# A change to a kernel

A Trainium2 kernel in raw Bass. Each change is traced through the code before it is run; then its result is given, and at the end why.

## The inputs

From the reference program:

~~~python
D_MODEL = 1024
BATCH = 1
SEQ = 512
DEPTH = 1
CHUNK = 64
Q_BLOCK = 128
HEAD_DIM = 64
H_FOX = 8
H_CHK = 8
W_FOX = H_FOX * HEAD_DIM
W_CHK = H_CHK * HEAD_DIM
LEFT_CHUNKS = 8
MAX_REL = 128
N_REL = 2 * MAX_REL + 1
N_BRANCH = 2
D_FF = 4 * D_MODEL
EPS = 1e-6
NEG = -1e30
N_IN = 3 * W_FOX + H_FOX + 3 * W_CHK + N_BRANCH * D_MODEL
SPLITS = tuple(np.cumsum([W_FOX, W_FOX, W_FOX, H_FOX, W_CHK, W_CHK, W_CHK]).tolist())
DEPTH_2 = 2
N_EVEN = (DEPTH_2 + 1) // 2
N_ODD = DEPTH_2 // 2
DN_ALPHA = (2.0 * DEPTH_2) ** 0.25
DN_BETA = (8.0 * DEPTH_2) ** -0.25
LN_EPS = 1e-5
RMS_EPS = 1e-6
GLA_HEADS = 4
GLA_DK = 64
GLA_DV = 128
GLA_GATE_RANK = 16
GLA_TAU = 16.0
GLA_QK = GLA_HEADS * GLA_DK
GLA_V = GLA_HEADS * GLA_DV
GLA_SPLITS = (GLA_QK, GLA_QK, GLA_V, GLA_V, GLA_GATE_RANK)
GLA_IN = sum(GLA_SPLITS)
GLA_OFFSETS = tuple(int(o) for o in np.cumsum(GLA_SPLITS)[:-1])
RW_HEADS = 8
RW_N = 64
RW_W = RW_HEADS * RW_N
RW_DECAY_RANK = 64
RW_A_RANK = 64
RW_GATE_RANK = 160
def setup_inputs(seed=0):
    out = dict(first_inputs(seed))
    for name, value in second_inputs(seed + 1).items():
        if name != "x":
            out[name + "_2"] = value
    return out
def setup_inputs(seed=0):
    import zlib
    import numpy as np
    out = dict(_drawn_inputs(seed))
    spreads = {}
    factors = {'norm1': 7.732,
     'norm2': 3.188,
     'gla_gate_b_2': 7.721,
     'gla_norm_g_2': 8.0,
     'rwkv_w2_2': 2.979,
     'rwkv_a0_2': 8.0,
     'rwkv_k_k_2': 8.0,
     'rwkv_k_a_2': 8.0,
     'rwkv_r_k_2': 3.261,
     'rwkv_ln_g_2': 8.0,
     'rwkv_ln_b_2': 8.0,
     'mla_q_norm_g_2': 8.0,
     'mla_w_q_b_2': 3.131,
     'mla_kv_norm_g_2': 8.0}
    for name, (base, spread) in spreads.items():
        noise = np.random.default_rng([zlib.crc32(name.encode()), seed]).standard_normal(out[name].shape)
        drawn = base * np.exp(spread * noise) if base else spread * noise
        out[name] = __import__('jax').numpy.asarray(drawn.astype(out[name].dtype))
    for name, factor in factors.items():
        out[name] = (out[name] * factor).astype(out[name].dtype)
    return out
~~~

## The kernel

This version passes the check below. Parts that the changes do not touch are left out, as marked.

~~~python
import math
from contextlib import ExitStack
import numpy as np
import concourse.bass as bass
from concourse import mybir
F32 = mybir.dt.float32
F32R = mybir.dt.float32r
BF16 = mybir.dt.bfloat16
I32 = mybir.dt.int32
ACT = mybir.ActivationFunctionType
ALU = mybir.AluOpType
AX = mybir.AxisListType
P = 128
T = 512
D = 1024
KD = D // P
NT = T // P
# ... lines 18 to 22 left out
RNCH = T // RC
# ... lines 24 to 27 left out
DN_ALPHA = 4.0 ** 0.25
# ... lines 29 to 32 left out
    def __init__(self, sem):
        self.sem, self.base = sem, 0
    def at(self, n):
        return self.sem, n + self.base
class Chain:
    def __init__(self, eng, signal, before=0):
        self.eng, self.counter, self.before, self.n = eng, signal, before, 0
# ... lines 40 to 44 left out
    def __init__(self, nc, ctx):
        self.nc, self.ctx, self.counters, self.stage_no, self.named = nc, ctx, {}, 0, 0
    def sb(self, ctx, name, shape, dtype=F32, side="left"):
# ... lines 48 to 55 left out
    def sig(self, name):
        if name not in self.counters:
            self.counters[name] = Signal(self.ctx.enter_context(self.nc.semaphore(name)))
        return self.counters[name]
# ... lines 60 to 72 left out
    nc, ctx = core.nc, core.ctx
    core.x = core.sb(ctx, "x", [P, KD, T])
    core.ident = core.sb(ctx, "ident", [P, P])
    core.ones = core.sb(ctx, "ones", [P, 32])
    core.mean_ones = core.sb(ctx, "mean_ones", [P, P])
    core.head_ones = core.sb(ctx, "head_ones", [P, P])
    core.centre = core.sb(ctx, "centre", [P, P])
    core.head_ident = core.sb(ctx, "head_ident", [P, HD])
    core.chunk_mask = core.sb(ctx, "chunk_mask", [P, P], BF16)
    core.tri = core.sb(ctx, "tri", [P, 2, P])
    core.in_chunk = core.sb(ctx, "in_chunk", [P, CPT, HD])
    core.scan_keep = core.sb(ctx, "scan_keep", [P, T])
    core.pick_pair_head = core.sb(ctx, "pick_pair_head", [P, 4, P])
    core.of_own_half = core.sb(ctx, "of_own_half", [P, HD])
# ... lines 87 to 93 left out
    for layer in range(2):
        for half in range(2):
            vectors += [(f"ln_g{layer}{half}", A["ln_g_2"][layer, half]),
                        (f"ln_b{layer}{half}", A["ln_b_2"][layer, half])]
    places, at = [], 0
# ... lines 99 to 104 left out
    core.places, core.row_tiles = places, -(-at // P)
    core.vec = core.sb(ctx, "vec", [P, core.row_tiles * P])
    core.v = {name: core.vec[:, at:at + n] for name, _, at, n in places}
# ... lines 108 to 143 left out
    core.AH = core.sb(ctx, "act_hi", [P, KD, T], F32R)
    core.AL = core.sb(ctx, "act_lo", [P, KD, T], F32R)
class Span:
    def __init__(self, signal, n):
        self.sem, self.before = signal.sem, signal.base
        signal.base += n
    def at(self, n):
        return self.sem, n + self.before
class Load:
    def __init__(self, n, kt, pieces, width, room):
        self.n, self.kt, self.pieces, self.width, self.room = n, kt, pieces, width, room
class Part:
    def __init__(self, weights, g, n, load):
        self.weights, self.g, self.n, self.load = weights, g, n, load
        assert n <= KD * P
# ... lines 159 to 163 left out
    def __init__(self, weights, g, n, pair, which):
        super().__init__(weights, g, n, pair.loads[which in "cd"])
        self.pair, self.which = pair, which
    def raw_there(self):
        w, i = self.weights, self.pair.i
        first, second = (w.landed_at(load) for load in self.pair.loads)
        return {"a": [first], "b": [w.sums.at(4 * i + 2)], "c": [w.sums.at(4 * i + 4)], "d": [second]}[self.which]
    def sources(self):
        S, (_, (_, a22)) = self.pair.seven.S, self.pair.blocks()
        found = {"a": self.weights.raw_of(self.pair.loads[0])[:, 0:2 * T], "b": S[:, 0:2 * T], "c": S[:, 2 * T:4 * T],
                 "d": a22}[self.which]
        return [(slice(0, self.n), found)]
class Pair:
    def __init__(self, weights, i, loads):
        self.weights, self.i, self.loads = weights, i, loads
    def blocks(self):
        return [self.weights.halves_of(load, self.seven) for load in self.loads]
class Weights:
    LOADS = 3
    def __init__(self, core, ctx):
        self.parts, self.loads, self.pairs = [], [], 0
# ... lines 185 to 187 left out
        self.hi, self.lo, self.used = core.sig("w_hi_ready"), core.sig("w_lo_ready"), core.sig("w_used")
        self.sums, self.made = core.sig("w_sums"), core.sig("seven_made")
        self.kept, self.added = core.sig("seven_kept"), core.sig("seven_added")
# ... lines 191 to 195 left out
        load.before, self.users[room] = self.users.get(room), load
        self.loads.append(load)
        return load
    def add(self, kt, tiles, pieces, width=P):
# ... lines 200 to 207 left out
        pair = Pair(self, self.pairs, [self.add_load(kt, pieces, P, room) for pieces, room in zip((first, second), rooms)])
        pair.loads[1].pair = pair
        self.pairs += 1
        self.singles = -(-self.singles // self.LOADS) * self.LOADS
        pair.parts = [PairPart(self, len(self.parts) + n, T if which == "d" else 2 * T, pair, which)
                      for n, which in enumerate("abcd")]
        self.parts += pair.parts
        pair.loads[0].freed = [self.sums.at(4 * pair.i + 4), self.lo.at(pair.parts[0].g + 1)]
        pair.loads[1].freed = [self.lo.at(pair.parts[3].g + 1)]
# ... lines 217 to 237 left out
        for k0, kt, at, width, src in load.pieces:
# ... lines 239 to 245 left out
    def loads_before(self, e, n):
        n = min(n, len(self.loads))
        for i in range(self.issued, n):
# ... lines 249 to 254 stand in the diff
    def bind(self, operand, ready, epilogue):
        self.operand, self.ready, self.epilogue = operand, ready, epilogue
    def part(self, u):
        return self.parts[u // self.group]
    def starts(self, u, k):
        return self.part(u) if k == 0 and u % self.group == 0 else None
    def ends(self, u, k):
        last = u % self.group == self.group - 1 or u == self.tiles - 1
# ... lines 263 to 268 stand in the diff
    def __init__(self, weights, name, tiles, kt, pieces):
        self.name, self.tiles, self.kt, self.group = name, tiles, kt, 1
        self.pairs = [weights.add_pair(kt, pieces(u), pieces(u + 1)) for u in range(0, tiles, 2)]
        self.parts = [part for pair in self.pairs for part in pair.parts]
    def bind_seven(self, seven):
        self.seven = seven
        for pair in self.pairs:
            pair.seven = seven
    def starts(self, u, k):
        return None
# ... lines 279 to 282 left out
    def __init__(self, weights, name, kt, pieces):
        self.name, self.tiles, self.kt, self.group, self.parts = name, 1, kt, 1, []
        self.load = weights.add_load(kt, pieces, self.WIDTH, weights.LOADS + 1)
    def keep_weights(self, core, ctx):
        self.load.tile = core.sb(ctx, f"w32_{self.name}", [P, self.kt * self.WIDTH])
    def starts(self, u, k):
        return None
# ... lines 290 to 304 left out
class TokenJob(Job):
    def __init__(self, weights, name, kt, pieces, together=1):
        self.name, self.tiles, self.kt, self.group, self.together = name, NT, kt, NT, together
        self.parts = [weights.add(2, 1, pieces(k), T) for k in range(0, kt, 2)]
    def starts(self, u, k):
        return self.parts[k // 2] if u == 0 and k % 2 == 0 else None
    def ends(self, u, k):
        return self.parts[k // 2] if u == NT - 1 and k % 2 else None
    def factors(self, g, s, k):
        w_hi, w_lo = (w[:, k % 2 * T:k % 2 * T + T] for w in g.split_of(self.parts[k // 2]))
        hi, lo = (x[:, s.u * P:(s.u + 1) * P] for x in self.operand(s, k))
        return (hi, w_hi), (lo, w_hi), (hi, w_lo)
def columns(w, first, kt):
    view = w.rearrange("(k p) n -> p k n", p=P)
    return lambda u: [(0, kt, 0, P, view[:, :, first + u * P:first + u * P + P])]
WHOLE = slice(0, T)
HALVES = (slice(0, T // 2), slice(T // 2, T))
EDGE = 4
class Sub:
    def __init__(self, job, u, cols, group=1):
        self.job, self.u, self.cols, self.group = job, u, cols, group
        self.pair = job.pairs[u // 2] if isinstance(job, SevenJob) else None
        self.starts = [job.starts(u, k) if cols.start == 0 else None for k in range(job.kt)]
        self.ends = [job.ends(u, k) if cols.stop == T else None for k in range(job.kt)]
# ... lines 329 to 335 stand in the diff
        self.late = range(0)
        on_boundary(core, ctx, "w_gap", 512)
        self.w_hi = [core.sb(ctx, f"w_hi{r}", [P, KD * P], F32R) for r in range(self.SLOTS)]
        self.w_lo = [core.sb(ctx, f"w_lo{r}", [P, KD * P], F32R) for r in range(self.SLOTS)]
        self.first, self.end = jobs[0].parts[0].g, jobs[-1].parts[-1].g + 1
        self.subs = []
        tiles = [(j, u) for j in jobs for u in range(j.tiles)]
        starts = {j.name: next(n for n, tile in enumerate(tiles) if tile[0] is j) for j in jobs}
        starts["end"] = len(tiles)
        self.edges = {}
        n = 0
        while n < len(tiles):
            behind = next((name for name in norms if starts[name] == n + self.tail_of(name)), None)
            ahead = next((name for name in norms if starts[name] == n), None)
            if behind or ahead:
                self.edges[behind or ahead, "tail" if behind else "head"] = len(self.subs)
                edge = self.tail_of(behind) if behind else EDGE
                for h in range(2):
                    for i in range(edge):
                        group = 1 if behind else (EDGE, 2)[h] if i == 0 else 0 if i < (EDGE, 2)[h] else 1
                        self.subs.append(Sub(*tiles[n + i], HALVES[h], group))
# ... lines 357 to 373 stand in the diff
                four = [4 * (s.pair.i % 2) + i for i in range(4)]
                s.banks, s.befores = [self.bank[b] for b in four], [before.get(b) for b in four]
# ... lines 376 to 394 left out
            epilogue = s.job.epilogue
# ... lines 396 to 404 left out
        self.made, self.made_act = Span(core.sig("g_made_dve"), made), Span(core.sig("g_made_act"), made_act)
    def tail_of(self, name):
        return self.tails.get(name, EDGE)
    def start_of(self, job):
        return next(s.n for s in self.subs if s.job is job)
    def last_sub(self, job, u):
        return [s for s in self.subs if s.job is job and s.u == u][-1]
    def sub_of(self, job, u, half):
        return next(s for s in self.subs if s.job is job and s.u == u and s.cols in (WHOLE, HALVES[half]))
# ... lines 414 to 440 left out
        parts = self.weights.parts
# ... lines 442 to 447 left out
    def split_high(self, e, part):
        w = self.weights
        for there in part.raw_there():
            e.wait_ge(*there)
        if self.first + self.SLOTS <= part.g < self.end:
            e.wait_ge(*w.used.at(part.g - self.SLOTS + 1))
        for at, src in part.sources():
            last = e.activation(self.split_of(part)[0][:, at], src, ACT.Copy)
        last.then_inc(w.hi.sem, 1)
    def split_low(self, e, part):
        w = self.weights
        e.wait_ge(*w.hi.at(part.g + 1))
        w_hi, w_lo = self.split_of(part)
        for at, src in part.sources():
            last = e.tensor_tensor(w_lo[:, at], src, w_hi[:, at].bitcast(F32), ALU.subtract)
        last.then_inc(w.lo.sem, 1)
    def multiply(self, e, group, between):
        w = self.weights
        kt = group[0].job.kt
        for k in range(kt):
# ... lines 468 to 480 stand in the diff
                    last.then_inc(w.used.sem, 1)
                elif k == kt - 1:
                    last.then_inc(self.partial.sem, 1)
    def run(self, *hooks):
# ... lines 485 to 487 left out
        def _(e):
# ... lines 489 to 494 left out
        def _(e):
# ... lines 496 to 500 left out
        def _(e):
# ... lines 502 to 578 left out
    def scalar(self, e, a, b):
        return
# ... lines 581 to 597 left out
    def __init__(self, core, g, jobs, norm, high_at, low_at, sums_at, made_at, extra, extra_free, splits, free=None,
                 high_free=None):
        self.core, self.g, self.w, self.norm, self.splits, self.free = core, g, core.weights, norm, splits, free
        self.high_free = high_free
        self.subs = [s for s in g.subs if s.job in jobs and s.group]
        name = core.name_of_next
        self.hi, self.lo = (core.alias(name(f"t_{s}"), [P, 4, 4, T // 2], F32R, at) for s, at in
                            (("hi", high_at), ("lo", low_at)))
# ... lines 606 to 609 left out
        self.kept = core.alias(name("kept"), [P, T // 2], F32, made_at + 5 * T * 2)
        self.extra = [core.alias(name("w32"), [P, T], F32, at)[:, :] for at in extra]
        self.extra_free = extra_free
        self.whole, self.made = Span(core.sig("t_whole"), 8), Span(core.sig("t_made"), 16)
# ... lines 614 to 774 left out
    def there(self, g, s):
        return g.dve_of(s)
# ... lines 777 to 780 left out
    def __init__(self, dst, func=None, scale=1.0):
        self.dst, self.func, self.scale = dst, func or ACT.Copy, scale
    def there(self, g, s):
        return g.act_of(s)
    def emptied(self, g, s):
        return g.act_of(s)
    def scalar(self, e, g, s):
        e.wait_ge(*g.finished(s))
        e.activation(self.dst(s.u)[:, s.cols], s.acc, self.func, scale=self.scale).then_inc(g.act.sem, 1)
    def vector(self, e, g, s):
        return
class KeepSum(Epilogue):
    DVE_STEPS = (2, 2)
    def __init__(self, dst, home=0):
        self.dst, self.home = dst, home
    def scalar(self, e, g, s):
        e.wait_ge(*g.finished(s))
        e.activation(self.dst, s.acc[self.home:self.home + NarrowJob.WIDTH, :], ACT.Copy).then_inc(g.act.sem, 1)
# ... lines 799 to 807 left out
    def scalar(self, e, g, s):
        e.wait_ge(*g.finished(s))
        for j in range(2):
            last = e.activation(self.dst(2 * s.u + j)[0:HD, s.cols], s.acc[HD * j:HD * j + HD, :], ACT.Copy,
                                scale=self.scale)
        last.then_inc(g.act.sem, 1)
class KeepShifted(Epilogue):
    def __init__(self, dst, share, shift, first=0, order=(0,)):
        self.dst, self.share, self.shift, self.shifted, self.order = dst, share, shift, shift.shifted, order
        self.rest = shift.rest[:, first:first + share.shape[1]]
    def scalar(self, e, g, s):
        e.wait_ge(*g.finished(s))
        g.dve_through(e, s.n - 2)
        u = self.order[s.u]
        e.activation(self.shifted[:, s.n % 2, 1:T], s.acc[:, 0:T - 1], ACT.Identity, scale=self.share[:, u:u + 1])\
         .then_inc(g.act.sem, 1)
# ... lines 824 to 829 left out
class Shift(Hook):
    def __init__(self, core, ctx, shares, shifted):
        self.shares, self.shifted = shares, shifted
        self.rest = core.sb(ctx, "shift_rest", [P, sum(share.shape[1] for share in shares)])
        self.made = Span(core.sig("shift_made"), 1 + len(shares))
    def wait(self, e):
        e.wait_ge(*self.made.at(1 + len(self.shares)))
    def vector_after(self, e, n):
        if n == self.behind:
            e.memset(self.shifted[:, :, 0:1], 0.0).then_inc(self.made.sem, 1)
            at = 0
            for share in self.shares:
                rest = self.rest[:, at:at + share.shape[1]]
                e.tensor_scalar(rest, share, -1.0, 1.0, ALU.mult, ALU.add).then_inc(self.made.sem, 1)
# ... lines 844 to 855 stand in the diff
         .then_inc(g.dve.sem, 1)
class ReluSquared(Epilogue):
    DVE_STEPS, ACT_STEPS = (1, 1), 1
    def __init__(self, r, y, high, low):
        self.r, self.y, self.high, self.low = r, y, high, low
    def emptied(self, g, s):
        return g.made_act.at(s.made_act)
    def scalar(self, e, g, s):
# ... lines 864 to 866 left out
        e.activation(r, s.acc, ACT.Relu).then_inc(g.made_act.sem, 1)
# ... lines 868 to 880 left out
    def __init__(self, core, tiles, *places):
        super().__init__(*places)
        self.squared, self.placed = Span(core.sig("seven_square"), tiles), Span(core.sig("seven_low"), tiles // 2)
# ... lines 884 to 908 left out
    def __init__(self, gate, y, high, low):
        self.gate, self.y, self.high, self.low = gate, y, high, low
# ... lines 911 to 942 left out
    def __init__(self, core, pairs, *tiles):
        super().__init__(*tiles)
        self.placed = Span(core.sig("seven_low"), pairs)
    def scalar(self, e, g, s):
        if s.u % 2:
            return super().scalar(e, g, s)
        e.wait_ge(*g.finished(s))
        if s.u:
            e.wait_ge(*g.made.at(s.made))
        e.activation(self.gate_of(s), s.acc, ACT.Silu).then_inc(g.act.sem, 1)
# ... lines 953 to 971 left out
    def __init__(self, gates, y, high, low, gates_ready):
        self.gates, self.y, self.high, self.low, self.gates_ready = gates, y, high, low, gates_ready
    def emptied(self, g, s):
        return g.made.at(s.made - 1) if s.u % 2 else g.dve_of(s)
    def scalar(self, e, g, s):
        if s.u % 2:
            e.wait_ge(*g.made.at(s.made))
            e.activation(self.high(s.u // 2), self.gates[:, s.u // 2, :], ACT.Copy).then_inc(g.act.sem, 1)
# ... lines 980 to 996 left out
    def __init__(self, core, src, high, low, after=(-1,) * KD):
        self.src, self.high, self.low, self.after = src, high, low, after
        self.hi, self.lo = Span(core.sig("lead_hi"), len(after)), Span(core.sig("lead_lo"), len(after))
        self.free = [None] * len(after)
# ... lines 1001 to 1015 left out
    def __init__(self, core, tile, func, after):
        self.tile, self.func, self.after = tile, func, after
        self.done = Span(core.sig("through"), len(after))
# ... lines 1019 to 1025 left out
    def __init__(self, k, cols, h, after, before):
        self.k, self.cols, self.h, self.after, self.before = k, cols, h, after, before
# ... lines 1028 to 1329 left out
def behind(core, gemm, name, before, **kinds):
    tail = gemm.edges[name, "tail"]
# ... lines 1332 to 1338 stand in the diff
def rms_between(core, g, name, before, g_vec, in_place):
    tail, head, a, b, kinds = behind(core, g, name, before, g=g_vec, in_place=in_place, eps=1e-6)
    squares = [Square(k, WHOLE, 0, tail - EDGE + k, tail - EDGE + (k | 3) + 1.5) for k in range(EDGE)]
# ... lines 1342 to 1346 left out
def ln_between(core, g, name, before, layer, half):
    tail, head, a, b, kinds = behind(core, g, name, before, g=core.v[f"ln_g{layer}{half}"],
                                     b=core.v[f"ln_b{layer}{half}"], eps=1e-5)
# ... lines 1350 to 1356 stand in the diff
    EARLY, LATE = (0, 1), (2, 3)
# ... lines 1358 to 1673 left out
    def __init__(self, core, ctx):
        self.core, self.tile = core, core.sb(ctx, "wide_mask", [P, T], BF16)
        self.made = Span(core.sig("wide_mask"), 2)
# ... lines 1677 to 1684 left out
    def __init__(self, core, src, high, low, steps, free):
        self.src, self.high, self.low, self.steps, self.free = src, high, low, steps, free
        self.hi, self.lo = Span(core.sig("split_hi"), KD), Span(core.sig("split_lo"), KD)
# ... lines 1688 to 1718 left out
    def place(self, g, n):
        self.g, self.n = g, n
# ... lines 1721 to 1787 left out
class Rope(Hook):
    STEPS = 12
    def __init__(self, core, ctx, A, scratch_at, first):
# ... lines 1791 to 1799 left out
        self.loaded, self.marked = Span(core.sig("rope_loaded"), 32), Span(core.sig("rope_marked"), 2)
        self.made, self.table = Span(core.sig("rope_made"), self.STEPS + 1), Span(core.sig("rope_table"), 2)
    def add(self, x, swapped, there, behind, places, scale=1.0, part=slice(0, P)):
        n = len(self.tiles)
        counts = [Span(self.core.sig("rope_swapped"), 32), Span(self.core.sig("rope_turned"), 3 if behind is not None else 3 * NT),
                  Span(self.core.sig("rope_placed"), 16 * len(places))]
        self.tiles.append((x, swapped, there, behind, places, scale, counts, part))
        return n
    def add_again(self, x, places):
        self.again = x, places, Span(self.core.sig("rope_again"), 16 * len(places))
# ... lines 1810 to 1813 left out
    def swap(self, e, n):
        x, swapped, there, _, _, _, (swaps, _, _), part = self.tiles[n]
        e.wait_ge(*there)
        for two in range(2):
            e.dma_start(swapped[part.start + two:part.stop:2, :], x[part.start + 1 - two:part.stop:2, :]).then_inc(swaps.sem, 16)
    def place(self, e, n):
        x, _, _, behind, places, _, (_, turned, placed), _ = self.tiles[n]
        e.wait_ge(*turned.at(3 if behind is not None else 3 * NT))
        for rows, dst in places:
            e.dma_start(dst, x[rows, :]).then_inc(placed.sem, 16)
    def turn(self, e, n):
# ... lines 1825 to 1828 left out
        for q in quarters:
            e.tensor_tensor(swapped[:, q], swapped[:, q], self.sine[:, q], ALU.mult).then_inc(turned.sem, 1)
            e.tensor_tensor(x[:, q], x[:, q], self.cosine[:, q], ALU.mult).then_inc(turned.sem, 1)
        e.wait_ge(*turned.at(2 * NT))
        for q in quarters:
            e.tensor_tensor(x[:, q], x[:, q], swapped[:, q], ALU.add).then_inc(turned.sem, 1)
    def load(self, e):
# ... lines 1836 to 1839 left out
        e.affine_select(out=self.parity[:, :], in_=self.parity[:, :], compare_op=ALU.not_equal, fill=-1.0, base=0,
# ... lines 1841 to 1852 stand in the diff
            self.place(e, n)
    def vector_after(self, e, n):
# ... lines 1855 to 1857 left out
        for x, swapped, there, behind, _, scale, (swaps, turned, _), part in self.tiles:
            if n == behind:
                x, swapped = x[part, :], swapped[part, :]
                e.wait_ge(*there)
                e.wait_ge(*self.table.at(2))
                e.wait_ge(*swaps.at(32))
                e.scalar_tensor_tensor(out=swapped, in0=swapped, scalar=scale, in1=self.sine[part, :], op0=ALU.mult,
                                       op1=ALU.mult).then_inc(turned.sem, 1)
                e.scalar_tensor_tensor(out=x, in0=x, scalar=scale, in1=self.cosine[part, :], op0=ALU.mult, op1=ALU.mult)\
                 .then_inc(turned.sem, 1)
                e.wait_ge(*turned.at(2))
                e.tensor_tensor(x, x, swapped, ALU.add).then_inc(turned.sem, 1)
# ... lines 1870 to 1905 left out
    def __init__(self, rope, free):
        self.rope, self.free = rope, free
# ... lines 1908 to 1911 left out
    def __init__(self, rope):
        self.rope = rope
# ... lines 1914 to 1916 left out
    def __init__(self, signal, names):
        self.counter, self.names = signal, list(names)
        self.index = {name: n + 1 for n, name in enumerate(self.names)}
        assert len(self.index) == len(self.names)
        self.marked = 0
# ... lines 1922 to 1925 left out
    def at(self, name, it=0, ahead=0):
        return self.counter.at(it * len(self.names) + (ahead * len(self.names) + self.index[name]))
# ... lines 1928 to 1930 left out
    def __init__(self, signal, names):
        super().__init__(signal, len(names))
        self.index, self.marked = {name: n + 1 for n, name in enumerate(names)}, 0
# ... lines 1934 to 2410 left out
def rwkv_chunks_stage(core, rw, decay, rate, gate, o, o_at, G, F, spare, at):
# ... lines 2412 to 2446 left out
    BANKS, FIRST = 7, 4
# ... lines 2448 to 2854 left out
            def add(p, j, power, old, new, part):
                e.wait_ge(*dve.of(f"X{power // 2}{j}.{p}"))
                dve.mark(tt(new[:, :, 1, :], old[:, :, 1, :], part, ALU.add), f"X{power}{j}.{p}")
# ... lines 2858 to 3251 left out
    def __init__(self, states, alpha):
        super().__init__(states.early, scale=1.0 / alpha)
# ... lines 3254 to 3257 left out
def plan(core, A):
# ... lines 3259 to 3261 left out
    def add(name, tiles, kt, pieces, group=1):
        jobs[name] = Job(w, name, tiles, kt, pieces, group)
# ... lines 3264 to 3296 left out
    odd = A["mla_w_in_2"][0]
    odd_k = odd.rearrange("(k p) n -> p k n", p=P)
    q_b = A["mla_w_q_b_2"][0].rearrange("(k p) (h n) -> p k h n", p=P, h=MLA_H)
# ... lines 3300 to 3306 stand in the diff
                                                            for t in range(2)], group=2)
# ... lines 3308 to 3314 stand in the diff
            if layer and c == len(CHUNKS) - 1:
# ... lines 3316 to 3392 left out
def mix_and_ffn(core, ctx, A, o, o_at, wide, wide_at):
# ... lines 3394 to 3406 left out
    def hidden_ready(up):
        def ready(e, s, k):
            if s.n == g.start_of(s.job):
                low = up.epilogue
                e.wait_ge(*(low.low_there(g, g.last_sub(up, k)) if isinstance(low, SevenRelu) else g.dve_of(g.last_sub(up, k))))
        return ready
    def mixed_ready(e, s, k):
        if s.u == 0:
            e.wait_ge(*g.dve_of(g.last_sub(J["branch"], 2 * k + 1)))
# ... lines 3416 to 3419 left out
    for c in range(4):
        tiles = r, y, tile_of(hid_hi), tile_of(hid_lo)
        J[f"up{c}"].bind(act, lambda e, s, k: norm2.wait(e, s, k), SevenRelu(core, KD, *tiles) if c else ReluSquared(*tiles))
# ... lines 3423 to 3429 left out
    J["glr"].bind(lambda s, k: core.x[:, k, :], lambda e, s, k: e.wait_ge(*final.scaled.at(2 * KD)), KeepSum(wide[0:NarrowJob.WIDTH, 15, :]))
# ... lines 3431 to 3443 left out
    there = lambda name, u: g.act_of(g.last_sub(J[name], u))
# ... lines 3445 to 3449 left out
    splits = [g.start_of(J["down0"]) + 2 + k for k in range(4)]
    seven = SevenProducts(core, g, [J[f"up{c}"] for c in range(1, 4)], norm2, wide_at, wide_at + KD * T * 4, o_at, o_at + 4 * T * 4,
                          (o_at + 7 * T * 4, gate_at), [norm2.lo_at(1, KD - 1), norm2.lo_at(1, KD - 2)], splits,
                          free=g.dve_of(g.last_sub(J["branch"], 2 * KD - 1)))
# ... lines 3454 to 3466 stand in the diff
            tiles = r, y, tile_of(hid_hi), tile_of(hid_lo)
            seven = isinstance(J[up], SevenJob)
            J[up].bind(act, lambda e, s, k: self.first_norm.wait(e, s, k),
# ... lines 3470 to 3478 left out
    def x_ready(self, e, s, k):
        if s.u == 0:
            self.first_norm.wait_placed(e)
    def hidden_ready(self, up):
        def ready(e, s, k):
            if s.n == self.g.start_of(s.job):
                low = up.epilogue
                e.wait_ge(*(low.placed.at(k + 1) if isinstance(low, SevenSilu) else self.g.dve_of(self.g.last_sub(up, 2 * k + 1))))
        return ready
    def norms(self, g, behind_ffn):
        J, layer = self.core.jobs, self.layer
# ... lines 3490 to 3493 left out
def even_out_to_end(core, ctx, A, o, o_at, out):
# ... lines 3495 to 3497 left out
    norm_at = core.wide_at + KD * size
# ... lines 3499 to 3501 left out
    hid_hi, hid_lo = (core.sb(ctx, f"hid_{s}", [P, KD, T], F32R) for s in ("hi", "lo"))
# ... lines 3503 to 3509 stand in the diff
    early = lambda u: (first_half, second_half)[u // 4][:, u % 4, :]
    states = States(core, o, wide[:, 0:4, :], decay, wide[:, 8:12, :], wide[:, 4:8, :], gate, wide[:, 12, :],
# ... lines 3512 to 3515 left out
    values_at = core.wide_at
# ... lines 3517 to 3519 left out
                   enumerate(("qr", "swapped")))
# ... lines 3521 to 3527 stand in the diff
        if s.u == 0:
            ffn.second_norm.wait_placed(e)
# ... lines 3530 to 3537 left out
    J["k_pe"].bind(lambda s, k: core.x[:, k, :], lambda e, s, k: ffn.second_norm.wait_placed(e), KeepSum(k_pe[turning, :], HD))
# ... lines 3539 to 3541 left out
    for quad in range(4):
        J[f"kn{quad}"].bind(operand_of(kv_hi, kv_lo), always, KeepHeads(lambda h, quad=quad: ks[:, quad % 2, h, :]))
        J[f"qr{quad}"].bind(act, q_normed, Keep(lambda u, quad=quad: qr[:, quad % 2, :]))
        J[f"qn{quad}"].bind(act, always, KeepHeads(lambda h, quad=quad: qs[:, quad % 2, h, :], scale=scale))
# ... lines 3546 to 3557 stand in the diff
                   level=(head + 6,), root=(head + 9,), scale=(head + 8,), readers=(v0,),
                   ready=lambda k, h: J["kv"].epilogue.there(g, g.sub_of(J["kv"], k, 1)))
    there = [g.last_sub(J["q"], k).n for k in range(6)]
    q_norm = Norm(core, tile_of(o), 6, [Square(k, WHOLE, 0, there[k], there[min(k | 3, 5)] + 1.5) for k in range(6)],
                  tile_of(core.AH), tile_of(core.AL), g=core.v["q_g"], eps=1e-6, features=MLA_Q, spans=(WHOLE,),
                  level=(v0 - 1,), root=(v0 + 3,), scale=(v0 + 2,), readers=(g.start_of(J["qr0"]),), lane=1,
# ... lines 3564 to 3572 stand in the diff
    rope.add(k_pe, swapped[:, 1, :], g.dve_of(g.last_sub(J["k_pe"], 0)), v0 + 3,
# ... lines 3574 to 3579 left out
    def ready(e, n):
        if n % 8 == 0:
            e.wait_ge(*g.act_of(g.last_sub(J[f"qn{n // 16}"], n // 8 % 2)))
        if n % 16 == 0:
            if n == 0:
                wide_mask.wait(e)
                rope.wait(e, 0)
            elif n == 16:
                rope.wait_again(e)
            rope.wait(e, n // 16 + 1)
# ... lines 3590 to 3593 left out
    places = []
# ... lines 3595 to 3601 left out
            places += [span[0][0] + place for place in LAST_PLACES]
    mla = PairAttention(core, bank[2:8], places, of_quad(qs), of_quad(ks),
# ... lines 3604 to 3617 stand in the diff
        left = behind + (i + 0.5) / n * total
        for sub, t in span:
# ... lines 3620 to 3624 left out
class TokenResidual(Epilogue):
    ACT_TAKES = (0, 0)
    def __init__(self, token_end, half):
        self.token_end, self.half = token_end, half
    def scalar(self, e, g, s):
        return
    def vector(self, e, g, s):
        x = self.token_end.rows(s.u, self.half)
        e.wait_ge(*g.finished(s))
        e.wait_ge(*self.token_end.kept.at(2 * s.u + self.half + 1))
        e.tensor_tensor(x, x, s.acc, ALU.add).then_inc(g.dve.sem, 1)
class TokenEnd(Hook):
    def __init__(self, core, ctx, A, out, x_at, rows_at):
# ... lines 3638 to 3646 left out
        self.levelled, self.inverted = Span(core.sig("end_levelled"), NT), Span(core.sig("end_inverted"), NT)
        self.rooted = Span(core.sig("end_rooted"), NT)
# ... lines 3649 to 3655 stand in the diff
    def gpsimd(self, e):
        e.wait_ge(*self.rows_free)
# ... lines 3658 to 3679 stand in the diff
                e.activation(self.root[:, t:t + 1], self.inverse[:, t:t + 1], ACT.Sqrt).then_inc(self.rooted.sem, 1)
    def vector_after(self, e, m):
# ... lines 3682 to 3690 left out
    def finish(self, e, t):
        mean, var = self.moments[:, t, 0:1], self.moments[:, t, 1:2]
        level, inverse, root = (s[:, t:t + 1] for s in (self.level, self.inverse, self.root))
# ... lines 3694 to 3696 left out
        e.tensor_scalar(level, var, 1e-5, None, ALU.add).then_inc(self.levelled.sem, 1)
        e.wait_ge(*self.levelled.at(t + 1))
        e.reciprocal(inverse, level).then_inc(self.inverted.sem, 1)
# ... lines 3700 to 3767 left out
~~~

## The check

Each version is built for the chip and then run in the instruction-level simulator with its race detector on. The run must end, and the outputs must be finite and agree with the reference within bounds. A version can fail by a data race, a semaphore race, a deadlock, NaN or inf, wrong values, a read of memory that it has not written, or a refusal by the build. The simulator fills memory that was never written with NaN and refuses most reads of bytes that still belong to an earlier tile.

## Change 1, to the kernel above

~~~diff
--- before.py
+++ after.py
@@ -249,6 +249,7 @@
             self.load(e, i)
         self.issued = max(self.issued, n)
 class Job:
+    SKIP = 0
     def __init__(self, weights, name, tiles, kt, pieces, group=1):
         self.name, self.tiles, self.kt, self.group = name, tiles, kt, group
         self.parts = [weights.add(kt, min(group, tiles - u), pieces(u)) for u in range(0, tiles, group)]
@@ -263,6 +264,19 @@
         return self.part(u) if k == self.kt - 1 and last else None
     def factors(self, g, s, k):
         (w_hi, w_lo), at = g.split_of(self.part(s.u)), (s.u % self.group * self.kt + k) * P
+        hi, lo = (x[:, s.cols] for x in self.operand(s, k))
+        return (w_hi[:, at:at + P], hi), (w_hi[:, at:at + P], lo), (w_lo[:, at:at + P], hi)
+class LateJob(Job):
+    def __init__(self, weights, name, tiles, kt, skip, pieces):
+        self.name, self.tiles, self.kt, self.group, self.SKIP = name, tiles, kt, tiles, skip
+        self.parts = [weights.add(kt - skip, tiles, pieces)]
+    def bind(self, operand, ready, epilogue, banks, free):
+        super().bind(operand, ready, epilogue)
+        self.banks, self.free = banks, free
+    def starts(self, u, k):
+        return self.parts[0] if u == 0 and k == self.SKIP else None
+    def factors(self, g, s, k):
+        (w_hi, w_lo), at = g.split_of(self.parts[0]), (s.u * (self.kt - self.SKIP) + k - self.SKIP) * P
         hi, lo = (x[:, s.cols] for x in self.operand(s, k))
         return (w_hi[:, at:at + P], hi), (w_hi[:, at:at + P], lo), (w_lo[:, at:at + P], hi)
 class SevenJob(Job):
@@ -329,7 +343,7 @@
 class Gemm:
     BANKS, FEW = 6, 2
     def __init__(self, core, ctx, jobs, norms=(), first_parts=9, slots=5, few_banks=None, bank=None, given=0, few_first=None,
-                 pair=None, ahead=None, home=None, tails=None):
+                 outermost={}, ahead=None, home=None, tails=None):
         self.core, self.ctx, self.weights, self.jobs, self.early = core, ctx, core.weights, jobs, first_parts
         self.given, self.ahead, self.home, self.tails = given, ahead, home, tails or {}
         self.SLOTS = slots
@@ -357,17 +371,18 @@
                 n += edge
             else:
                 j, u = tiles[n]
-                together = j.together if isinstance(j, TokenJob) else 2 if isinstance(j, SevenJob) or (j, u) == (pair, 0) else 1
+                together = j.together if isinstance(j, TokenJob) else 2 if isinstance(j, SevenJob) else outermost.get(j, 1) if u == 0 else 1
                 for i in range(together):
-                    self.subs.append(Sub(j, u + i, WHOLE, 0 if i else together))
+                    self.subs.append(Sub(*tiles[n + i], WHOLE, 0 if i else together))
                 n += together
         self.bank = bank or [core.ps(ctx, f"acc{r}", [P, T]) for r in range(self.BANKS)]
         few, before = False, {}
         partial, made, made_act, acts, dves, found = 0, 0, 0, 0, 0, {}
         for n, s in enumerate(self.subs):
-            few = (few or s.job is few_banks) and not (s.job is pair and s.u == 2)
-            b = n % (self.FEW if few else States.ROOM if s.job is few_first else self.BANKS)
-            s.n, s.acc, s.before = n, self.bank[b][:, s.cols], before.get(b)
+            late = isinstance(s.job, LateJob)
+            few = (few or s.job is few_banks) and not late
+            b = s.job.banks[s.u] if late else n % (self.FEW if few else States.ROOM if s.job is few_first else self.BANKS)
+            s.n, s.acc, s.before = n, self.bank[b][:, s.cols], s.job.free if late else before.get(b)
             if s.pair is None:
                 before[b] = lambda s=s: s.job.epilogue.emptied(self, s)
             elif s.group:
@@ -468,13 +483,15 @@
             between(group[0].n + len(group) * k / kt, group[0].n + len(group) * (k + 1) / kt)
             for s in group:
                 j, part = s.job, s.starts[k]
-                if k == 0 and s.before:
+                if k < j.SKIP:
+                    continue
+                if k == j.SKIP and s.before:
                     e.wait_ge(*s.before())
                 if part:
                     e.wait_ge(*w.lo.at(part.g + 1))
                 j.ready(e, s, k)
                 first, second, third = j.factors(self, s, k)
-                e.matmul(s.acc, *first, start=(k == 0), stop=False)
+                e.matmul(s.acc, *first, start=(k == j.SKIP), stop=False)
                 e.matmul(s.acc, *second, start=False, stop=False)
                 last = e.matmul(s.acc, *third, start=False, stop=(k == kt - 1))
                 if s.ends[k]:
@@ -844,12 +861,12 @@
                 at += share.shape[1]
 class Residual(Epilogue):
     ACT_TAKES = (0, 0)
-    def __init__(self, core, alpha=1.0, x_ready=always):
-        self.x, self.alpha, self.x_ready = core.x, alpha, x_ready
+    def __init__(self, core, alpha=1.0, x_ready=always, first=0):
+        self.x, self.alpha, self.x_ready, self.first = core.x, alpha, x_ready, first
     def scalar(self, e, g, s):
         return
     def vector(self, e, g, s):
-        x = self.x[:, s.u, s.cols]
+        x = self.x[:, self.first + s.u, s.cols]
         e.wait_ge(*g.finished(s))
         self.x_ready(e, s, 0)
         e.scalar_tensor_tensor(out=x, in0=x, scalar=self.alpha, in1=s.acc, op0=ALU.mult, op1=ALU.add)\
@@ -1332,7 +1349,8 @@
     head = gemm.edges.get((name, "head"), len(gemm.subs))
     edge = gemm.tail_of(name)
     a, b = tail + edge - 1, tail + 2 * edge - 1
-    found = dict(ready=lambda k, h: before.epilogue.there(gemm, gemm.sub_of(before, k, h)), readers=(head, head + EDGE))
+    spots = before if isinstance(before, list) else [(before, k) for k in range(KD)]
+    found = dict(ready=lambda k, h: spots[k][0].epilogue.there(gemm, gemm.sub_of(*spots[k], h)), readers=(head, head + EDGE))
     if name != "end":
         found |= dict(high=tile_of(core.AH), low=tile_of(core.AL))
     return tail, head, a, b, found | kinds
@@ -1350,7 +1368,7 @@
     f = g.tail_of(name) // EDGE
     squares = [Square(k, HALVES[0], 0, a, a + 1 + 1.75 * f) for k in range(KD)]
     squares += [Square(k, HALVES[1], 1, b, head + 2.75) for k in range(KD)]
-    return LayerNorm(core, squares=squares, mean=(a + 1 + 0.5 * f, head + 0.5), centre=(a, b), level=(a + f, b),
+    return LayerNorm(core, squares=squares, mean=(a + 1 + 0.5 * f, head + 1.25), centre=(a, b), level=(a + f, b),
                      root=(a + 1 + 3.0 * f, head + 3.25), scale=([(b - f, 0, 4, 2, 1), (b, 4, KD, 2, 0)], b), halved=f == 2, **kinds)
 WINDOW = 2 * P
 class Start(Hook):
@@ -1841,12 +1859,12 @@
                         pattern=[[-2, HD]], channel_multiplier=1).then_inc(self.marked.sem, 1)
         e.wait_ge(*self.marked.at(2))
     def gpsimd(self, e):
+        self.swap(e, 1)
         self.place(e, 0)
-        self.swap(e, 1)
+        self.place(e, 1)
         x, places, placed = self.again
         for rows, dst in places:
             e.dma_start(dst, x[rows, :]).then_inc(placed.sem, 16)
-        self.place(e, 1)
         for n in range(2, len(self.tiles)):
             self.swap(e, n)
             self.turn(e, n)
@@ -3300,7 +3318,11 @@
     kv_b = A["mla_w_kv_b_2"][0].rearrange("(k p) (h n) -> p k h n", p=P, h=MLA_H)
     for layer, mixed in enumerate(("even_w_out_2", "mla_w_out_2")):
         if layer:
-            add("mix1", KD, KD, columns(A[mixed][0], 0, KD))
+            mix_k = A[mixed][0].rearrange("(k p) n -> p k n", p=P)
+            add("mix1_early", 2, 6, lambda u: [(0, 6, 0, P, mix_k[:, 0:6, (2 + u) * P:(3 + u) * P])])
+            add("mix1", 2, KD, columns(A[mixed][0], 0, KD))
+            jobs["mix1_late"] = LateJob(w, "mix1_late", 2, KD, 6, [(0, 2, t * P, P, mix_k[:, 6:KD, (2 + t) * P:(3 + t) * P]) for t in range(2)])
+            add("mix1_tail", 4, KD, columns(A[mixed][0], 4 * P, KD))
         for half in "ab" if layer == 0 else "":
             rows = A[mixed][0][T * (half == "b"):T * (half == "b") + T].rearrange("(k p) n -> p k n", p=P)
             add(f"mix0{half}", KD, 4, lambda u, rows=rows: [(0, 4, t * P, P, rows[:, :, (u + t) * P:(u + t + 1) * P])
@@ -3308,7 +3330,7 @@
         up, down = A["ffn_w_gate_up_2"][layer], A["ffn_w_down_2"][layer]
         for c, (first, n) in enumerate(CHUNKS):
             pieces = lambda u, first=first, up=up: columns(up, u % 2 * FFN2 + (first + u // 2) * P, KD)(0)
-            if layer == 0 and c or layer and c == 1:
+            if c:
                 jobs[f"up{layer}{c}"] = SevenJob(w, f"up{layer}{c}", 2 * n, KD, pieces)
             else:
                 add(f"up{layer}{c}", 2 * n, KD, pieces)
@@ -3454,13 +3476,13 @@
     g.run(lead, sigmoids, norm2, seven, final, shift, gla, core.first_pair)
     core.stage_no += 1
 class SwigluFfn:
-    def __init__(self, core, layer, tmp, hid_hi, hid_lo, mixed, token_end=None):
+    def __init__(self, core, layer, tmp, hid_hi, hid_lo, early, mixed, token_end=None):
         J = core.jobs
         self.core, self.layer = core, layer
         r, y = tmp
         act = operand_of(core.AH, core.AL)
-        self.names = mixed
-        self.mix = J[self.names[-1]]
+        self.names = [job.name for job in dict.fromkeys(job for job, _ in early + mixed)]
+        self.mix = mixed
         for c in range(len(CHUNKS)):
             up, down = f"up{layer}{c}", f"down{layer}{c}"
             self.names.append(up)
@@ -3503,7 +3525,7 @@
     qs, ks = (core.alias(f"mla_{s}", [P, 2, 4, T], F32, hid_at + n * KD * size) for n, s in enumerate("qk"))
     tmp_at = nc.sbuf_base
     tmp = [core.sb(ctx, f"tmp_{s}", [P, 2, T]) for s in "ry"]
-    ffn = SwigluFfn(core, 0, tmp, hid_hi, hid_lo, ["mix0a", "mix0b"])
+    ffn = SwigluFfn(core, 0, tmp, hid_hi, hid_lo, [(core.jobs["mix0a"], 0)], [(core.jobs["mix0b"], u) for u in range(KD)])
     wide = core.wide
     assert core.recurrent_at == hid_at
     decay, first_half, gate, second_half = core.recurrent
@@ -3521,7 +3543,8 @@
     pair_attention_space(core, ctx, (o_at + 6 * size, norm_at, norm_at + 2 * size))
     act = operand_of(core.AH, core.AL)
     end = TokenEnd(core, ctx, A, out, values_at, norm_at + 4 * size)
-    odd = SwigluFfn(core, 1, tmp, hid_hi, hid_lo, ["mix1"], token_end=end)
+    mixed = [(J[name], u) for name, n in (("mix1", 2), ("mix1_late", 2), ("mix1_tail", 4)) for u in range(n)]
+    odd = SwigluFfn(core, 1, tmp, hid_hi, hid_lo, [(J["mix1_early"], 0)], mixed, token_end=end)
     def normed(e, s, k):
         ffn.second_norm.wait(e, s, k)
     def x_placed(e, s, k):
@@ -3546,12 +3569,15 @@
     names = ffn.names + ["kv", "q", "k_pe"]
     names += ["v0", "kn0", "qr0", "qn0", "v1", "qr1", "kn1", "qn1", "qr2", "kn2", "qn2", "qr3", "kn3", "qn3"]
     split = MixSplit(core, tile_of(o), tile_of(core.AH), tile_of(core.AL), SPLIT_STEPS, core.weights.used.at(J["qn3"].parts[-1].g + 1))
-    J["mix1"].bind(act, split.ready, Residual(core, DN_ALPHA, x_placed))
+    J["mix1_early"].bind(act, split.ready, Residual(core, DN_ALPHA, x_placed, 2))
+    J["mix1"].bind(act, split.ready, Residual(core, DN_ALPHA))
+    J["mix1_late"].bind(act, always, Residual(core, first=2), (2, 3), lambda: split.attention.exped.at(split.attention.UNITS))
+    J["mix1_tail"].bind(act, always, Residual(core, DN_ALPHA, first=4))
     g = Gemm(core, ctx, [J[name] for name in names + odd.names], norms=("up00", "kv", "up10"), few_banks=J["v1"], bank=bank, given=8,
-             few_first=J["mix0a"], pair=J["mix1"], tails={"up00": KD})
+             tails={"up00": KD}, few_first=J["mix0a"], outermost={J["mix1_early"]: 2, J["mix1"]: 4})
     states.g = g
     ffn.norms(g, "kv")
-    end.place(g, core.stat_bank, J["down11"], J["up12"], (J["last0"], J["last1"]), g.made.at(g.last_sub(J["up11"], 15).made))
+    end.place(g, core.stat_bank, J["down11"], J["last0"], (J["last0"], J["last1"]), g.made.at(g.last_sub(J["up12"], 15).made))
     head, v0 = g.edges["kv", "head"], g.start_of(J["v0"])
     kv_norm = Norm(core, tile_of(o, 6), 2, [Square(k, WHOLE, 0, head + 4 + k, head + 7) for k in range(2)],
                    tile_of(kv_hi), tile_of(kv_lo), g=core.v["kv_g"], eps=1e-6, features=MLA_KV, spans=(WHOLE,),
@@ -3564,9 +3590,9 @@
                   free=kv_norm.summed.at(2), free_bank=kv_norm.inverted.at(1),
                   ready=lambda k, h: J["q"].epilogue.there(g, g.sub_of(J["q"], k, 1)))
     odd.norms(g, None)
-    rope = Rope(core, ctx, A, values_at, g.start_of(J["up00"]) + 5)
+    rope = Rope(core, ctx, A, values_at, g.start_of(J["up00"]) + 4)
     wide_mask = WideMask(core, ctx)
-    splits = [g.start_of(J["down00"]) + 3 + k for k in range(4)]
+    splits = [g.start_of(J["down00"]) + 2 + k for k in range(4)]
     extra = norm_at + 14 * KD * P, tmp_at + size
     even_seven = SevenProducts(core, g, [J["up01"], J["up02"]], ffn.first_norm, core.wide_at, o_at, norm_at, norm_at + 8 * KD * P,
                                extra, [ffn.first_norm.hi.at(2 * KD), g.act_of(g.last_sub(J["up00"], 10))], splits, high_free=rope.table.at(2))
@@ -3604,14 +3630,14 @@
                         lambda kt, head: v[:, kt, HD * head:HD * head + HD], tile_of(o), causal, ready, turn=3, split=split)
     split.attention = mla
     splits = [g.start_of(J["down10"]) + 2 + k for k in range(4)]
-    odd_seven = SevenProducts(core, g, [J["up11"]], odd.first_norm, core.wide_at, o_at, norm_at, norm_at + 8 * KD * P,
+    odd_seven = SevenProducts(core, g, [J["up11"], J["up12"]], odd.first_norm, core.wide_at, o_at, norm_at, norm_at + 8 * KD * P,
                               (norm_at + 14 * KD * P, tmp_at + size), [g.dve_of(g.last_sub(J["up10"], 11))], splits)
-    g.late = range(g.start_of(J["v1"]), g.start_of(J["mix1"]))
+    g.late = range(g.start_of(J["v1"]), g.start_of(J["mix1_early"]))
     g.run(wide_mask, states, RopeLoad(rope, states.dve.of("lo3")), ffn.first_norm, even_seven, ffn.second_norm, kv_norm, RopeFirst(rope), q_norm, rope, mla,
           odd.first_norm, odd_seven, end)
     core.stage_no += 1
 SPLIT_STEPS = (51, 52, 53, 54, 55, 57)
-LAST_PLACES = [0.5, 0.7, 0.9] + [1.03 + 0.11 * n for n in range(13)]
+LAST_PLACES = [0.5, 0.7, 0.9] + [1.04 + 0.22 * n for n in range(9)] + [3.02 + 0.33 * n for n in range(4)]
 def places_over(span, n, behind):
     total, found = sum(t for _, t in span) - behind, []
     for i in range(n):
@@ -3649,7 +3675,7 @@
         self.centred, self.done = Span(core.sig("end_centred"), 2 * NT), Span(core.sig("end_done"), 2 * NT)
     def place(self, g, bank, before, beside, last, rows_free):
         self.g, self.bank, self.before, self.rows_free = g, bank, before, rows_free
-        self.turn_at = g.start_of(beside) + 2
+        self.turn_at = g.start_of(beside) + 2.0
         self.subs = [[g.last_sub(job, t) for job in last] for t in range(NT)]
     def rows(self, t, half):
         return self.x[:, t, half * T:(half + 1) * T]
@@ -3658,22 +3684,25 @@
         for dst, src in zip((self.g_rows, self.b_rows), self.sources):
             e.dma_start(dst[:, :], src.partition_broadcast(P)).then_inc(self.loaded.sem, 16)
     def tensor(self, e, a, b):
-        for n in range(2 * NT):
-            if a <= self.turn_at + n < b:
-                t, half = divmod(n, 2)
-                if n == 0:
+        for t in range(NT):
+            if a <= self.turn_at + t / 2 < b:
+                if t == 0:
                     e.wait_ge(*self.g.dve_of(self.g.last_sub(self.before, KD - 1)))
-                if n >= 2:
-                    e.wait_ge(*self.kept.at(n - 1))
-                for k in range(4):
-                    last = e.transpose(self.bank[n % 2][:, k * P:(k + 1) * P],
-                                       self.core.x[:, 4 * half + k, t * P:(t + 1) * P], self.core.ident[:, :])
-                last.then_inc(self.turned.sem, 1)
+                    e.wait_ge(*self.rows_free)
+                for half in range(2):
+                    if t:
+                        e.wait_ge(*self.kept.at(2 * t + half - 1))
+                    for k in range(4):
+                        last = e.transpose(self.bank[half][:, k * P:(k + 1) * P],
+                                           self.core.x[:, 4 * half + k, t * P:(t + 1) * P], self.core.ident[:, :])
+                    last.then_inc(self.turned.sem, 1)
+    def scalar(self, e, a, b):
+        for t in range(NT):
+            if a <= self.turn_at + t / 2 < b:
+                for half in range(2):
+                    e.wait_ge(*self.turned.at(2 * t + half + 1))
+                    e.activation(self.rows(t, half), self.bank[half][:, :], ACT.Copy).then_inc(self.kept.sem, 1)
     def scalar_after(self, e, m):
-        n = m - self.turn_at
-        if 0 <= n < 2 * NT:
-            e.wait_ge(*self.turned.at(n + 1))
-            e.activation(self.rows(*divmod(n, 2)), self.bank[n % 2][:, :], ACT.Copy).then_inc(self.kept.sem, 1)
         for t in range(NT):
             if m == self.subs[t][1].n:
                 e.wait_ge(*self.inverted.at(t + 1))
~~~

### Trace

1. Hunks in diff order.
   - `Job.SKIP = 0`; a new `LateJob` with one part of `kt - skip` rows.
   - `Gemm` takes `outermost` in place of `pair`; late subs take `job.banks` and `job.free`.
   - `multiply` skips `k < j.SKIP` and starts accumulation at `k == j.SKIP`.
   - `Residual` gains `first`; `behind` takes a list of (job, u).
   - The LayerNorm half-1 mean moves from `head + 0.5` to `head + 1.25`.
   - `Rope.gpsimd` is reordered.
   - `mix1` splits into `mix1_early`, `mix1`, `mix1_late`, `mix1_tail`; `up12` becomes a `SevenJob`.
   - Rope start, `splits`, `LAST_PLACES`, `late` and `end.place` change.
   - `TokenEnd` transposes move to `last0`, and their ACT copies move to `scalar`.

2. Is the arithmetic complete? `mix1_early` u=0,1 covers columns of tiles 2,3 over k=0..5 and does x = DN_ALPHA·x + acc at x[2], x[3]. `mix1_late` covers tiles 2,3 over k=6,7 with alpha 1.0 and `first=2`, so x gains the remainder once. `mix1` covers tiles 0,1, and the tail covers 4..7 with `first=4`. Every (tile, k) is counted once, and alpha is applied once per tile.

3. Late weight offsets: the pieces put tile t at `t * P` with two k rows, and `factors` reads `(s.u * 2 + k - 6) * P`: 0, P, 2P, 3P. This is the layout `Job.factors` uses with kt=2, group=2. The two-tile pieces of `mix0` have the same form. `Sub.starts` has 8 entries, non-None at u=0,k=6. `ends` uses `part(u)=parts[u//2]=parts[0]`, non-None at u=1,k=7.

4. Groups by hand: early u=0 gives `together`=2, so tiles n, n+1. `mix1` u=0 gives 4, so `tiles[n + i]` is mix1 0,1 then late 0,1, in `odd.names` order. Then n is the start of the tail, and `starts["up10"] == n + 4` opens the tail edge exactly. Parts end in the order early0, early1, mix1 0, mix1 1, late, which is the order of g and of the `used` counter. With 5 slots, late part g=L waits `used` at L-4, a part before early0. No cycle over slots.

5. Banks: from `v1` on b = n % 2. The early pair takes 0 and 1, and the mix1 pair again takes 0 and 1, waiting at k=0 on the early residuals through `before`. Late takes 2 and 3 and waits `exped.at(UNITS)`. Could the attention still own these banks? `bank[2:8]` starts there. In the group at k=6, mix1's `split.ready` runs before late's matmuls, and late adds the exp wait. Which attention banks hold scores is in lines left out. The printed lines show a deliberate wait on the exps and nothing against it. Late sets `few` False, so the tail uses n % 6 after mix1 has passed k=7, when all of o has been split.

6. Does late read x before early wrote it? Both are DVE instructions, and the Trainium skill's VectorE page says program order there does not make a read-after-write safe. Here PE waits the early residual's `dve` count at mix1 k=0, and late's `finished` follows PE's later matmuls. The chain closes it. `x_placed` is kept on early, the first DVE writer; the later residuals follow it.

7. `LAST_PLACES`: 3 + 9 + 4 = 16, as before (3 + 13). Taking the early group at [1,3) with k steps of 1/3 and mix1 at [3,7) with steps of 0.5, step 51 is at 1.04 before k=0, step 57 at 2.36 and early k=5 at 2.667. The last place is 3.02 + 0.99 = 4.01, before mix1 k=3. Old step 57 at 1.69 preceded old k=5 at 2.25. Do DVE epilogues block later steps? Old places up to 2.35 crossed from one sub of the pair into the next, so hooks run over the whole group; 4.01 lies inside the four-sub group.

8. LayerNorm mean at `head + 1.25`: the head group has four subs and k steps of 0.5, so the mean issues before k=2. PE then needs half 0 of k=0,1, scaled at `b-f` for 0..4. A DVE wait on this mean at b cannot block those tiles. No cycle.

9. Rope: `swap(1)` now waits qr0 before `place(0)`, and the first attention unit needs qr0 too. qr0's product needs no placement. Tile 0 uses `swapped[:, 1, :]`; whether swap(1) targets the other half stands in lines left out. The repeat, moved after `place(1)`, serves only n==16. Placement of tile 0 keeps its own `turned` wait. The earlier Rope position and `down00 + 2` alter only positions, as `high_free=rope.table.at(2)` remains.

10. `up12` as `SevenJob`: is index 15 present? `up10`'s used index 11 suggests 12 tiles there, and `up11` had 15. `up12` needs 16 tiles; CHUNKS is left out, and 6, 8, 8 fits. `even_seven` already takes both seven-jobs of layer 0. `hidden_ready` has the `SevenSilu` branch.

11. `TokenEnd`: `rows` lies at `core.wide_at`, which is also t_hi of `odd_seven`, and the pair banks (4..7 on odd pairs) can include the stat banks. PE now waits `rows_free`, the last `made` of `up12`, before the first transpose. That orders the bank reads and the t_hi reads; ACT follows through `turned`. Values: t=0 yields turned 1,2; t=1 waits kept 1 and 2; t=3 half 1 waits kept 6 and yields turned 8. ACT copies to kept 1..8 in the same order. `TokenResidual` still waits `kept.at(2u+half+1)`.

12. Could ACT waiting on `turned` in `scalar` stall the weight splits PE needs? Positions are `last0` + 2.0, 2.5, 3.0, 3.5. With a four-token group these precede k=4..7, and PE issues each transpose before that k's matmuls. Parts for k=0..3 must be split earlier. The split lookahead is left out; five slots allow it.

13. Weighing: no printed line gives a failure. The riskiest new accesses are late's write of banks 2 and 3, closed by the `exped` wait after `split.ready`, and the rows and stat banks in `last0`, closed by the `rows_free` wait on PE. The residual risk is a race or stall in omitted lines. Forecast: it passes.

Verdict before the run: it passes the check (chance of passing: 73 in 100).

### Result

The version failed with a semaphore race.

~~~text
SemaphoreRace: Pool (I-13107) increments semaphore 221:rope_swapped from 32 to 48 and is not ordered after DVE (I-23941)'s wait for it >= 32, which can be met by Pool (I-13098) (incremented it to 16), Pool (I-13099) (incremented it to 32) and also by Pool (I-13099) (incremented it to 32) and this update: on hardware the wait may pass after either.
~~~

## Trying a fix

All tiles share `rope_swapped`, 32 counts each. Tile 0's two swaps (I-13098, I-13099) bring it to 16 and 32; DVE I-23941 is `e.wait_ge(*swaps.at(32))` in `vector_after`; Pool I-13107, 32 to 48, is the first DMA of `swap(1)`. Formerly `place(0)` came first, and its wait on `turned` put `swap(1)` behind that DVE wait. The moved `self.swap(e, 1)` lost this: parts of its increment can replace missing parts of tile 0's. A repair can order it after the wait or after the counted increments. Waiting in `swap` for the previous 32 keeps the new order. `rope_placed` likely has the same slip: `swap(1)`'s completion no longer covers `place(0)`, so `place` needs the matching wait.

~~~diff
--- before.py
+++ after.py
@@ -1832,4 +1832,6 @@
     def swap(self, e, n):
         x, swapped, there, _, _, _, (swaps, _, _), part = self.tiles[n]
+        if n:
+            e.wait_ge(*self.tiles[n - 1][6][0].at(32))
         e.wait_ge(*there)
         for two in range(2):
@@ -1837,4 +1839,6 @@
     def place(self, e, n):
         x, _, _, behind, places, _, (_, turned, placed), _ = self.tiles[n]
+        if n:
+            e.wait_ge(*self.tiles[n - 1][6][2].at(16 * len(self.tiles[n - 1][4])))
         e.wait_ge(*turned.at(3 if behind is not None else 3 * NT))
         for rows, dst in places:
~~~

Each swap and placement now starts after the previous tile's full count, so no later increment can stand in for one that a wait counts. Both waits name DMAs that Pool has already issued, so they add no cycle, and the new Pool order stays. The remaining risk is a fault elsewhere that the first message hid, such as the shifted places, the late banks or the end transposes; most of their waits are printed. A pass is more likely than not. Chance of passing: 77 in 100.

The patched version passed the check.

The pass confirms that the `swap` wait cures the reported race and keeps the moved `swap(1)` ahead of `place(0)`; the patched version was not run on a chip. `swap(1)` can no longer be in flight together with tile 0's swaps, nor `place(1)` with `place(0)`. The `place` wait rests partly on left-out lines and was not run alone, so its need is unproven. From tile 2 on, the `swap` wait likely adds no order.

## Why change 1 failed

For a wait for at least a count, an increment that it does not count is safe when ordered after the wait, or after the increments that the wait counted. Before the change `turned.at(3)` in `place(0)` gave the first order; the patched version gives the second.

A chip could meet the fault: the Trainium skill's DMA page says two DMAs in flight on one semaphore can satisfy a wait before the first has landed, with stale data observed on trn2. DVE could then multiply a tile that is only partly swapped. This kernel on a chip was not run.

The trace in hindsight. Step 9 went wrong. It asked whether `swap(1)` had its input, which half of `swapped` it touched, and noted "Placement of tile 0 keeps its own `turned` wait". It took that wait as protecting only the placement, and did not notice that it had also held back everything behind it on Pool.

The printed code was enough to find this: `core.sig("rope_swapped")` in `add`, the two DMAs in `swap`, and `vector_after`, which waits `swaps.at(32)` before the three `turned` increments that `place` waits for. Step 13 then said "no printed line gives a failure", and named banks 2 and 3 and the `TokenEnd` rows as the riskiest accesses, leaving the Pool reorder out.

To carry over. When DMA-issuing calls on one queue are reordered, list which semaphore each increments and check that every later increment is still ordered after each earlier wait on that semaphore, or after the increments which that wait counts, since a wait that moved behind may have been what ordered them.
